# A change to a kernel

A Trainium2 kernel in Tile. Each change is traced through the code before it is run; then its result is given, and at the end why.

## The inputs

From the reference program:

~~~python
D_MODEL = 1024
BATCH = 1
SEQ = 256
DEPTH = 2
N_MIXERS = 2
HEAD_DIM = 64
N_HEADS = D_MODEL // HEAD_DIM
N_RWKV = (DEPTH + 1) // 2
N_MOBA = DEPTH // 2
DECAY_LORA = max(32, int(round(1.8 * D_MODEL ** 0.5 / 32)) * 32)
AAA_LORA = max(32, int(round(1.8 * D_MODEL ** 0.5 / 32)) * 32)
GATE_LORA = max(32, int(round(0.6 * D_MODEL ** 0.8 / 32)) * 32)
GN_EPS = HEAD_DIM * 1e-5
MOBA_BLOCK = 256
MOBA_TOPK = 3
Q_CHUNK = 128
ROPE_THETA = 10000.0
D_FF = -(-8 * D_MODEL // (3 * 256)) * 256
ALPHA = (2 * DEPTH) ** 0.25
BETA = (8 * DEPTH) ** -0.25
LN_EPS = 1e-5
kernel_name = 'rwkv7_moba_deepnorm_hybrid'
_drawn_inputs = setup_inputs
def setup_inputs(seed: int = 0) -> dict:
    key = jax.random.key(seed)
    ks = iter(jax.random.split(key, 32))
    C, H, N, F = D_MODEL, N_HEADS, HEAD_DIM, D_FF
    nrm = lambda shape, s: jax.random.normal(next(ks), shape, jnp.float32) * s
    return {
        'x': nrm((BATCH, SEQ, C), 1.0),
        'rwkv_mu': jax.random.uniform(next(ks), (N_RWKV, 6, C), jnp.float32),
        'rwkv_w_rkv': nrm((N_RWKV, 3, C, C), C ** -0.5),
        'rwkv_w0': jax.random.uniform(next(ks), (N_RWKV, C), jnp.float32, -5.0, 0.5),
        'rwkv_w1': nrm((N_RWKV, C, DECAY_LORA), C ** -0.5),
        'rwkv_w2': nrm((N_RWKV, DECAY_LORA, C), 0.5 * DECAY_LORA ** -0.5),
        'rwkv_a0': nrm((N_RWKV, C), 0.1),
        'rwkv_a1': nrm((N_RWKV, C, AAA_LORA), C ** -0.5),
        'rwkv_a2': nrm((N_RWKV, AAA_LORA, C), 0.5 * AAA_LORA ** -0.5),
        'rwkv_g1': nrm((N_RWKV, C, GATE_LORA), C ** -0.5),
        'rwkv_g2': nrm((N_RWKV, GATE_LORA, C), GATE_LORA ** -0.5),
        'rwkv_k_k': 0.85 + nrm((N_RWKV, C), 0.05),
        'rwkv_k_a': 1.0 + nrm((N_RWKV, C), 0.05),
        'rwkv_r_k': nrm((N_RWKV, H, N), 0.1),
        'rwkv_gn_g': 1.0 + nrm((N_RWKV, C), 0.05),
        'rwkv_gn_b': nrm((N_RWKV, C), 0.02),
        'rwkv_w_o': nrm((N_RWKV, C, C), BETA * C ** -0.5),
        'moba_w_qkv': nrm((N_MOBA, C, 3 * C), C ** -0.5),
        'moba_w_o': nrm((N_MOBA, C, C), BETA * C ** -0.5),
        'ffn_w_in': nrm((DEPTH, C, 2 * F), C ** -0.5),
        'ffn_w_down': nrm((DEPTH, F, C), BETA * F ** -0.5),
        'ln_mix_g': 1.0 + nrm((DEPTH, C), 0.05),
        'ln_mix_b': nrm((DEPTH, C), 0.02),
        'ln_ffn_g': 1.0 + nrm((DEPTH, C), 0.05),
        'ln_ffn_b': nrm((DEPTH, C), 0.02),
    }
def setup_inputs(seed=0):
    import zlib
    import numpy as np
    out = dict(_drawn_inputs(seed))
    spreads = {}
    factors = {'rwkv_w1': 8.0,
     'rwkv_w2': 8.0,
     'rwkv_a0': 6.288,
     'rwkv_k_k': 8.0,
     'rwkv_k_a': 5.326,
     'rwkv_gn_g': 6.049,
     'rwkv_gn_b': 8.0}
    for name, (base, spread) in spreads.items():
        noise = np.random.default_rng([zlib.crc32(name.encode()), seed]).standard_normal(out[name].shape)
        drawn = base * np.exp(spread * noise) if base else spread * noise
        out[name] = __import__('jax').numpy.asarray(drawn.astype(out[name].dtype))
    for name, factor in factors.items():
        out[name] = (out[name] * factor).astype(out[name].dtype)
    return out
~~~

## The kernel

This version passes the check below. Parts that the changes do not touch are left out, as marked.

~~~python
import math
from contextlib import ExitStack
import concourse.bass as bass
import concourse.tile as tile
from concourse import mybir
from concourse._compat import with_exitstack
F32 = mybir.dt.float32
F32R = mybir.dt.float32r
AF = mybir.ActivationFunctionType
ALU = mybir.AluOpType
AX = mybir.AxisListType
PSUM = bass.MemoryType.PSUM
D = 1024
T = 256
H = 16
HD = 64
KT = D // 128
FF = 2816
NJ = FF // 128
C = 64
NC = T // C
ALPHA = 4.0 ** 0.25
LN_EPS = 1e-5
GN_EPS = HD * 1e-5
DEC = math.exp(-0.5)
# ... lines 26 to 35 stand in the diff
MARGIN = 0.9
FILLS = (2, 2, 2, 2, 1, 1, 1, 1)
FILLI = (0, 0, 0, 0)
FREE = 8
LAG = 2
KPS = 4
W2AT = 1
SELAT = 5
SPLITR = True
LATE = 0.93
FENCE = True
GQ = -1
GW = "T"
HELD = 0
RING = True
CUTS = (tuple(slice(*x) for x in ((0, 512), (512, 1024))), tuple(slice(*x) for x in ((0, 512), (512, 1024))),
        tuple(slice(*x) for x in ((512, 1024), (0, 512))))
OFF = ('ka', 'kb1', 'xxv')
MIXR = 'dve'
MIXA = "dve"
BON = 'pool'
BONW = 'g'
ORDERED = False
PL = {'wo0': [0, 1, 2, 3, 4, 5, 6, 7, 8, 9, 10, 11], 'qkv': [0, 1, 2, 3, 4, 5, 6, 7], 'wo1': [4, 5, 6, 7], 'v': [0, 1, 2, 3, 4, 5, 6, 7], 'in1': [2, 3]}
LD = {}
MIXV = 'dve'
MIXG = 'pool'
def LEADS(specs):
    res, n = {}, {}
    for i, x in enumerate(specs):
        k = n[x[0]] = n.get(x[0], -1) + 1
        if x[0] in LD:
            a, b, c = LD[x[0]]
            if a <= k < b:
                res[i] = c
    return res
def POOLED(specs):
    res, n = set(), {}
    for i, x in enumerate(specs):
        k = n[x[0]] = n.get(x[0], -1) + 1
        if k in PL.get(x[0], ()):
            res.add(i)
    return res
MU, W0, A0, KK, KA, RK, GNG, GNB = 0, 48, 56, 64, 72, 80, 88, 96
ORDER = mybir.DependencyInfo(mybir.DependencyClass.NoSync, mybir.DependencyReason.DATA)
class Stream:
    def __init__(self, engines, wp, slot, specs, I, gates):
# ... lines 83 to 85 left out
        self.wp, self.slot, self.specs, self.I, self.gates = wp, slot, specs, I, gates
        self.nl = self.nu = 0
        self.raw, self.sp, self.freed, self.done, self.ring = {}, {}, {}, {}, []
        self.split = [Event() for _ in specs]
        self.used = [Event() for _ in range(len(specs) + 1)]
    def load(self, upto):
        while self.nl < len(self.specs) and (self.nl < upto or self.specs[self.nl][1] == "native"):
            i = self.nl
            name, kind, a, b, rows, src = self.specs[i]
            if kind == "native":
                raw = self.slot([1024], f"nat{i}")
            else:
                raw = self.wp.tile([128, 1024], F32, tag="raw", name=f"raw{i}", bufs=RAW)
# ... lines 99 to 106 left out
    def run(self):
        for i, (name, kind, a, b, rows, src) in enumerate(self.specs):
# ... lines 109 to 119 left out
            hl = []
            for t in ("hi", "lo")[:1 if kind in ("stack", "cast") else 2]:
                if kind in ("keep", "cast"):
                    x = self.slot([1024], f"{t}{i}", F32R)
                else:
                    x = self.wp.tile([128, 1024], F32R, tag=t, name=f"{t}{i}", bufs=SPL)
                hl.append(x[:rows, :a * b].rearrange("p (a b) -> p a b", a=a))
# ... lines 127 to 248 left out
class Engine:
    def __init__(self, tc, eng, name, clk):
        self.tc, self.eng, self.name, self.clk, self.last, self.held = tc, eng, name, clk, None, None
    def __getattr__(self, op):
        f = getattr(self.eng, op)
        def call(*args, **kw):
            ins = f(*args, **kw).ins
            self.clk.charge(self.name, op, args, kw)
            if op != "dma_start":
                held = self.last if self.clk.ordered else self.held
                if held is not None:
# ... lines 260 to 268 left out
class Issue:
    def __init__(self, clk):
        self.clk, self.now, self.parts, self.n = clk, 0.0, [], 0
    def add(self, rank, gen, thin=False):
        self.parts.append([rank, self.n, 0.0, gen, self.clk.floor, thin])
        self.n += 1
    def reach(self, ev, *aps):
        ev.t = max(self.now, self.clk.ready(*aps))
# ... lines 277 to 283 left out
    def when(self, y):
# ... lines 285 to 290 left out
        return self.clk.ready(*(y if isinstance(y, (tuple, list)) else (y,)))
    def run(self):
        while self.parts:
            self.now = max(self.now, self.clk.free.get("PE", 0.0))
            known = [(t, p) for t, p in ((self.when(p[2]), p) for p in self.parts) if t is not None]
            self.now = max(self.now, min(t for t, _ in known))
            ready = [(t, p) for t, p in known if t <= self.now]
            low = self.clk.low(self.now)
            t, part = min(ready, key=lambda x: (low and x[1][5], x[1][0], x[1][1]))
            part[4] = self.clk.floor = max(part[4], t)
            try:
                part[2] = next(part[3])
            except StopIteration:
                self.parts.remove(part)
def weight_specs(a):
    specs = []
    def s1(name, key, idx, kind="split", cols=128):
        specs.append((name, kind, KT, cols, 128, a[key][idx]))
    def s2(name, key, cb, kind="split"):
        for q in range(4):
            specs.append((name, kind, 2, 512, 128, a[key][cb * 4 + q]))
    def ffn(i):
        for n in range(2 * FIRST):
            specs.append((f"in{i}", "split", 4, 256, 128, a[f"w_if{i}"][n]))
        for j in range(FIRST, NJ):
            for u in range(2):
                s1(f"in{i}", f"w_in{i}", (j - FIRST) * 2 + u)
            if LAG <= j < NJ - TAIL + LAG:
                specs.append((f"down{i}", "split", 1, 1024, 128, a[f"w_dn{i}"][j - LAG]))
        for j in range(NJ - TAIL, NJ):
            specs.append((f"down{i}", "keep", 1, 1024, 128, a[f"w_dn{i}"][j]))
    for p in range(KT):
        s1("k", "w_k", p, "native" if p < 2 else "split")
        if p == W2AT:
            for n in range(2):
                specs.append(("w2", "keep", 1, 1024, 128, a["w_2"][n]))
        if p == SELAT:
            specs.append(("sel", "cast", KT, 128, 48, a["selT"]))
    for p in range(KT):
        s1("r", "w_r", p)
# ... lines 331 to 340 left out
    for n, cb in enumerate((0, 2, 4, 1, 3, 5)):
        s2("qkv", "w_qkv", cb, "keep" if n == 0 else "split")
    for q in range(4):
        for cb in range(2):
# ... lines 345 to 348 left out
def trunk(ctx, tc, a, out):
# ... lines 350 to 353 left out
    const = ctx.enter_context(tc.tile_pool(name="const", bufs=1))
    wp = ctx.enter_context(tc.tile_pool(name="wp", bufs=2))
    sm = ctx.enter_context(tc.tile_pool(name="sm", bufs=2))
    tp = ctx.enter_context(tc.tile_pool(name="tp", bufs=NSLOT))
    pp = ctx.enter_context(tc.tile_pool(name="pp", bufs=8, space=PSUM))
    l0 = ctx.enter_context(ExitStack())
    early = ctx.enter_context(ExitStack())
    ep = early.enter_context(tc.tile_pool(name="ep", bufs=8))
    uid = [0]
    def nm(s):
        uid[0] += 1
        return f"{s}{uid[0]}"
    def bank(name):
        return pp.tile([128, 512], F32, tag="ps", name=nm(name))
    def slot(shape, name, dtype=F32):
        return tp.tile([128] + shape, dtype, tag="t4", name=nm(name))
    def early_slot(shape, name, dtype=F32):
        return ep.tile([128] + shape, dtype, tag="e4", name=nm(name))
    def half_slot(name, dtype=F32):
        return sm.tile([128, 2, T], dtype, tag="w2", name=nm(name), bufs=6)
    I = Issue(clk)
    E = {}
    def ev(name):
        return E.setdefault(name, Event())
    W = Stream((sync, act, dve, pool), wp, slot, weight_specs(a), I, {"wo0": ev(GW), **({"qkv": ev(f"hs0{NJ - 1 - GQ}")} if GQ >= 0 else {})})
    for i in range(2):
        at = [n for n, x in enumerate(W.specs) if x[0] == f"in{i}"][0]
        nxt = [n for n in range(at + 2 * FIRST, len(W.specs)) if W.specs[n][1] == "split"]
        for n in range(2 * FIRST):
            W.hold[nxt[n]] = ev(f"held{i}{n}")
    def mm(ps, lhsT, rhs, start, stop, **kw):
        pe.matmul(ps, lhsT, rhs, start=start, stop=stop, **kw)
    def tr(ps, src):
        pe.transpose(ps, src, ident)
    def table(fn, after):
        t = sm.tile([128, 1], F32, tag="tbl", name=nm("tbl"))
        act.activation(t, after, fn, bias=eps_ln, scale=0.0)
# ... lines 391 to 406 left out
    w1a1 = slot([KT, 128], "w1a1")
# ... lines 408 to 414 left out
    dve.tensor_scalar(ommu, vec[:, 0:48], -1.0, 1.0, ALU.mult, ALU.add)
    omka = const.tile([128, 8], F32, name="omka")
    dve.tensor_scalar(omka, vec[:, KA:KA + 8], -1.0, 1.0, ALU.mult, ALU.add)
    selrk = const.tile([128, KT, 2], F32, name="selrk")
    def pieces(new=slot):
        return [(new([4, T], "xhi", F32R), new([4, T], "xlo", F32R)) for _ in range(2)]
    def split(hi, lo, src, done=None, eng=dve):
        yield src
        act.copy(out=hi, in_=src)
        yield hi
        eng.tensor_tensor(lo, src, hi.bitcast(F32), ALU.subtract)
        if done is not None:
# ... lines 427 to 434 left out
    def c4(x):
        return x.rearrange("p a (c t) -> p a c t", c=NC)
# ... lines 437 to 440 left out
    def mm_s1(ps, w, xs, name=None):
        n = 0
        for k in range(KT):
            if name is not None and k % 2 == 0:
                yield ev(f"{name}{k // 2}")
            xh, xl = xs[k // 4]
            for ww, xx in ((w[0], xh), (w[1], xh), (w[0], xl)):
                mm(ps, ww[:, k, :], xx[:, k % 4, :], start=(n == 0), stop=(n == 3 * KT - 1))
# ... lines 449 to 451 left out
    def mm_s2(ps, w, xs, k0, half, first, last):
        n = 0
        for kk in range(2):
            xh, xl = xs[(k0 + kk) // 4]
            k = (k0 + kk) % 4
            for ww, xx in ((w[0], xh), (w[1], xh), (w[0], xl)):
                mm(ps, xx[:, k, TOK[half]], ww[:, kk, :], start=(first and n == 0), stop=(last and n == 5))
                n += 1
    def load_gb(g_, b_):
        res = []
        for src in (g_, b_):
            t = slot([D], "gb")
            act.dma_start(t, bass.AP(tensor=src.tensor, offset=src.offset, ap=[[0, 128], [1, D]]))
            res.append(t)
        return res
    def turn(src, q, name):
        ps = bank(name)
        for k in range(4):
            tr(ps[:, k * 128:(k + 1) * 128], src[:, (q * 4 + k) * 128:(q * 4 + k + 1) * 128])
        return ps.rearrange("p (k t) -> p k t", k=4)
    def layer_norm(hps, x, gb, cuts, done):
        g, b = gb
        st = sm.tile([128, 3, 6], F32, tag="lnst", name=nm("lnst"))
        for n, sl in enumerate(cuts):
            h = hps[sl.start // 512][:, sl.start % 512:sl.start % 512 + sl.stop - sl.start]
            yield h
            dve.scalar_tensor_tensor(x[:, sl], x[:, sl], ALPHA, h, ALU.mult, ALU.add)
            dve.bn_stats(st[:, n, :], x[:, sl])
        mv = sm.tile([128, 2], F32, tag="lnmv", name=nm("lnmv"))
        dve.bn_aggr(mv, st[:, :len(cuts), :])
        rs = sm.tile([128, 1], F32, tag="lnrs", name=nm("lnrs"))
        yield mv
        act.activation(rs, mv[:, 1:2], AF.Sqrt, bias=eps_ln, scale=1.0)
        dve.scalar_tensor_tensor(x[:, :512], x[:, :512], mv[:, 0:1], g[:, :512], ALU.subtract, ALU.mult)
        yield rs
        dve.reciprocal(rs, rs)
        for cb in range(2):
            sl = slice(cb * 512, cb * 512 + 512)
            if cb == 1:
                dve.scalar_tensor_tensor(x[:, sl], x[:, sl], mv[:, 0:1], g[:, sl], ALU.subtract, ALU.mult)
            dve.scalar_tensor_tensor(x[:, sl], x[:, sl], rs, b[:, sl], ALU.mult, ALU.add)
            done(cb)
            yield 0.0
    def norm_and_turn(ev_in, hps, x, gb, xs, half, done, cuts):
        yield ev_in
        fin = count(2, lambda: I.reach(done, xs[0][1][:, :, TOK[half]], xs[1][1][:, :, TOK[half]]))
        def turned(q):
            def part():
                yield x[:, q * 512:(q + 1) * 512]
                v = turn(x, q, "tr")
                I.add(1, split(xs[q][0][:, :, TOK[half]], xs[q][1][:, :, TOK[half]], v, done=fin))
            I.add(1, part())
        yield from layer_norm(hps, x, gb, cuts, turned)
    mixed = {}
    xx = [slot([4, T], "xx") for _ in range(2)]
    def shifts():
        for u in range(4):
            q, o = u // 2, (u % 2) * 2
            yield xT[q][:, o:o + 2, :]
            pool.tensor_tensor(xx[q][:, o:o + 2, :], xT[q][:, o:o + 2, 0:T], xT[q][:, o:o + 2, 1:T + 1], ALU.subtract)
    raws = {}
    def mix(rank, name, n, new=None, first=False, eng=dve):
        xs = mixed[name] = pieces(new) if new is not None else [slot([4, T], "mix") for _ in range(2)]
        left = count(4, lambda: I.reach(ev(name), *(p for x in xs for p in (x if new is not None else (x,)))))
        def fin(u):
            I.reach(ev(f"{name}{u}"), *(x[:, (u % 2) * 2:(u % 2) * 2 + 2, :] for x in (xs[u // 2] if new is not None else xs[u // 2:u // 2 + 1])))
            left()
        def part(u):
            q, o = u // 2, (u % 2) * 2
            m = half_slot("mx") if new is not None else xs[q][:, o:o + 2, :]
            mus = [vec[:, MU + n * 8 + u * 2 + k:MU + n * 8 + u * 2 + k + 1] for k in range(2)]
            x0, x1, d = xT[q][:, o:o + 2, 0:T], xT[q][:, o:o + 2, 1:T + 1], xx[q][:, o:o + 2, :]
            yield x1
            if first:
                for k in range(2):
                    i = n * 8 + u * 2 + k
                    act.activation(m[:, k, :], x1[:, k, :], AF.Copy, scale=ommu[:, i:i + 1])
                yield m
                for k in range(2):
                    dve.scalar_tensor_tensor(m[:, k, :], x0[:, k, :], mus[k], m[:, k, :], ALU.mult, ALU.add)
            else:
                yield ev("xx")
                if eng is dve:
                    yield I.idle("DVE")
                if eng is pool:
                    i = MU + n * 8 + u * 2
                    pool.tensor_tensor(m, d, vec[:, i:i + 2, None].to_broadcast([128, 2, T]), ALU.mult)
                    pool.tensor_tensor(m, m, x1, ALU.add)
                else:
                    for k in range(2):
                        dve.scalar_tensor_tensor(m[:, k, :], d[:, k, :], mus[k], x1[:, k, :], ALU.mult, ALU.add)
# ... lines 543 to 545 left out
            if new is not None:
# ... lines 547 to 561 left out
        ps = bank("lora")[:, :T]
# ... lines 563 to 594 left out
        hi, lo = (x[:, 0, :] for x in lora2[n])
# ... lines 596 to 619 left out
    AR = [slot([2, NC, 2, C], "AR") for _ in range(4)]
# ... lines 621 to 632 left out
        for hf in range(2):
# ... lines 634 to 647 left out
        ps = bank("rnT")
        pool.tensor_tensor(rnT, scanm[:48], scanm[:48], ALU.subtract)
        yield ev("w22")
        for hf in range(2):
            tr(ps[:16, TOK[hf]], rn[:, hf * 16:hf * 16 + 16])
        yield ps[:16, :T]
        act.copy(out=rnT[:16], in_=ps[:16, :T])
# ... lines 655 to 657 left out
    def weigh(u):
# ... lines 659 to 663 left out
        for j in range(2):
            p = u * 2 + j
            on("ka").tensor_scalar(w[:, j, :], av[g][:, o + j, :], vec[:, KA + p:KA + p + 1], omka[:, p:p + 1],
                              ALU.mult, ALU.add)
        for j, x in enumerate(ksrc[u]):
            js = slice(0, 2) if len(ksrc[u]) == 1 else j
            dve.tensor_tensor(kg[g][:, o:o + 2, :][:, js], x, w[:, js], ALU.mult)
# ... lines 671 to 673 left out
        for hp in range(2):
            r = HALF[hp]
            on(f"kb{hp}").tensor_tensor(KB[u][r, :, :, hp, :], c4(kg[g][r, o:o + 2, :]), c4(Gi[g][r, o:o + 2, :]), ALU.mult)
        yield I.idle("DVE")
        on("av").tensor_tensor(av[g][:, o:o + 2, :], av[g][:, o:o + 2, :], Gi[g][:, o:o + 2, :], ALU.mult)
        I.reach(ev(f"kd{u}"), KB[u], av[g][:, o:o + 2, :])
    SC = SCh = None
    BKt = [slot([2, 2, NC, C], "BKt") for _ in range(4)]
    KB = [slot([2, NC, 2, C], "KB") for _ in range(4)]
    sb = const.tile([128, 2, 16], F32, name="sb")
    rk = {}
    def keys(q):
        g, o = q // 2, (q % 2) * 2
        yield ev("rn")
        rb = bank("rb")
        for j in range(2):
            mm(rb[:, j * T:(j + 1) * T], lora2[2][0][:, q * 2 + j, :], rnT, True, True)
        kk = kkr[g][:, o:o + 2, :]
        yield rb
        dve.tensor_tensor(kk, kk, a2(rb), ALU.mult)
        yield ev(f"G{g}")
        for j in range(2):
            dve.scalar_tensor_tensor(AR[q][:, j, :, 0, :], kkr[g][:, o + j, :].rearrange("p (c t) -> p c t", c=NC),
                                     -1.0, G[g][:, o + j, :, 0:C], ALU.mult, ALU.mult)
        yield ev(f"kd{q}")
        for hp in range(2):
            r = HALF[hp]
            on(f"kk{hp}").tensor_tensor(KB[q][r, :, :, 1 - hp, :], c4(kkr[g][r, o:o + 2, :]), c4(av[g][r, o:o + 2, :]), ALU.mult)
        I.reach(ev(f"kb{q}"), KB[q], AR[q][:, :, :, 0, :])
    def receptance(q, ps):
# ... lines 704 to 707 left out
        dve.tensor_tensor(AR[q][:, :, :, 1, :], c4(r), G[g][:, o:o + 2, :, 1:C + 1], ALU.mult)
        I.reach(ev(f"ar{q}"), AR[q][:, :, :, 1, :])
# ... lines 710 to 712 left out
        dve.tensor_tensor(rk[q], r, kg[g][:, o:o + 2, :], ALU.mult)
        I.reach(ev(f"rk{q}"), rk[q])
    def scores(q):
        yield ev(f"kb{q}")
        yield ev(f"ar{q}")
        yield ev("SC")
        fin = count(4, lambda: I.reach(ev(f"sc{q}"), SC[:, :, q * 2:q * 2 + 2]))
        def done(j, hp, ps):
            dve.tensor_tensor(SC[:, hp, q * 2 + j], ps.rearrange("p (c t) -> p c t", c=NC),
                              mask[:, None, :].to_broadcast([128, NC, 128]), ALU.mult)
            fin()
        for j in range(2):
            for hp in range(2):
                rs = HALF[hp]
                ps = bank("sc")
                for c in range(NC):
                    mm(ps[:, c * 128:(c + 1) * 128], KB[q][rs, j, c].rearrange("p o t -> p (o t)"),
                       AR[q][rs, j, c].rearrange("p o t -> p (o t)"), True, True)
                I.after(ps, done, j, hp, ps)
                yield 0.0
    def transposed(q):
# ... lines 734 to 745 stand in the diff
            yield ev(f"rk{q}")
            for hf in range(2):
                for j in range(2):
                    p = q * 2 + j
                    mm(ps[:, hf * 16 + p * 2:hf * 16 + p * 2 + 2], rk[q][:, j, TOK[hf]], selrk[:, p, :], True, True)
        yield ps[:, :32]
        act.copy(out=sb, in_=ps[:, :32].rearrange("p (a h) -> p a h", a=2))
# ... lines 753 to 756 left out
    def inverse():
        LT, TT, TN = slot([32, 32], "LT"), slot([32, 32], "TT"), slot([32, 32], "TN")
        tmp = sm.tile([128, 256], F32, tag="tmp", name="tmp", bufs=1)
# ... lines 760 to 762 left out
        for q in range(1, 4):
            yield ev(f"sc{q}")
# ... lines 765 to 771 left out
        for j in range(31):
            n, m = j + 1, 31 - j
            c = 0 if n <= 8 or not SPLITR else 8 if n <= 16 else 16
            for step in range(2):
                for r0, r1 in ((0, c), (c, n)) if c else ((0, n),):
                    t3 = tmp[:, r0 * m:r1 * m].rearrange("p (a b) -> p a b", a=r1 - r0)
                    if step == 0:
                        dve.tensor_tensor(t3, LT[:, j:j + 1, j + 1:].to_broadcast([128, r1 - r0, m]),
                                          TT[:, r0:r1, j:j + 1].to_broadcast([128, r1 - r0, m]), ALU.mult)
# ... lines 781 to 783 left out
        nps, tps = [bank("n1") for _ in range(2)], [bank("t21") for _ in range(2)]
        for hp in range(2):
            I.add(4, merge(hp, TN, nps, tps), True)
        for hp in range(2):
# ... lines 788 to 798 left out
    ready = count(4, lambda: I.reach(ev("T"), SC))
    def merge(hp, TN, nps, tps):
        r = 64 * (1 - hp)
        lo, hi = slice(r, r + 32), slice(r + 32, r + 64)
        parts = [(q, slice(q * 16, q * 16 + 16)) for q in range(2)]
        yield ev(f"TN{hp}")
        for q, hs in parts:
            for i in range(16):
                mm(nps[q][hi, i * 32:(i + 1) * 32], blk(hp, 0, 1)[:, q * 16 + i, :], TN[lo, q * 16 + i, :], True, True)
            I.after(nps[q][hi], lambda q, hs: act.copy(out=TN[hi, hs, :], in_=nps[q][hi].rearrange("p (h s) -> p h s", h=16)), q, hs)
        yield from fill(FILLI[hp])
        yield ev(f"back1{hp}")
        def done(q, hs):
            act.copy(out=blk(hp, 0, 1)[:, hs, :], in_=tps[q][lo].rearrange("p (h s) -> p h s", h=16))
            ready()
        for q, hs in parts:
            yield TN[hi, hs, :]
            for i in range(16):
                mm(tps[q][lo, i * 32:(i + 1) * 32], TN[hi, q * 16 + i, :], blk(hp, 1, 1)[:, q * 16 + i, :], True, True)
            I.after(tps[q][lo], done, q, hs)
        yield from fill(FILLI[2 + hp])
    vt = [slot([D], "v") for _ in range(2)]
    UV = [slot([2, KT, HD], "UV") for _ in range(NC)]
    yt = [slot([H, HD], "y") for _ in range(2)]
    filled = [0]
    def fill(n=1):
        for _ in range(n):
# ... lines 826 to 831 left out
    def recurrence():
        S, zs, sp, fins = [None, None], [None, None], [None, None], {}
        group = [(f, i, f * 4 + i, slice(i * 64, (i + 1) * 64)) for f in range(2) for i in range(4)]
        def each(f):
            for i in range(4):
                for hp in range(2):
                    yield i, f * 4 + i, slice(i * 64, (i + 1) * 64), hp, HALF[hp], HALF[1 - hp]
        def z_done(f, z):
            zs[f] = sm.tile([128, 4, HD], F32, tag="zs", name=nm("zs"))
            act.copy(out=zs[f], in_=z[:, :256].rearrange("p (h d) -> p h d", h=4))
# ... lines 842 to 853 stand in the diff
            for hp, cp in ((0, dve.tensor_copy), (1, act.copy)):
                ur = HALF[1 - hp]
                cp(out=UV[c][ur, hp, f * 4:f * 4 + 4, :], in_=u[ur, :256].rearrange("p (h d) -> p h d", h=4))
            I.reach(ev(f"u{f}"), UV[c][:, :, f * 4:f * 4 + 4, :])
        def step_u(f, c):
            yield ev(f"zs{f}")
            u = bank("u")
            for i, p, ds, hp, vr, ur in each(f):
                mm(u[ur, ds], SC[ur, hp, p, c, 0:64], zs[f][ur, i, :], True, True)
            E[f"u{f}"] = Event()
            I.after(u[:, :256], u_done, f, c, u)
        def s_done(f, c, s):
# ... lines 866 to 878 stand in the diff
            for i, p, ds, hp, vr, ur in each(f):
                mm(s[vr, ds], BKt[p // 2][:, p % 2, hp, c, :], UV[c][:, hp, p, :], True, True)
            E[f"S{f}"] = Event()
            I.after(s[:, :256], s_done, f, c, s)
        def y_done(f, c, y):
            y3 = yt[c // 2].rearrange("p (h a) d -> p a h d", a=2)
            for hp in range(2):
                act.copy(out=y3[HALF[c % 2], hp, f * 4:f * 4 + 4], in_=y[HALF[hp], :256].rearrange("p (h d) -> p h d", h=4))
            fins[f, c // 2]()
        def step_y(f, c, Sc):
# ... lines 889 to 891 left out
            y = bank("y")
            for i, p, ds, hp, vr, ur in each(f):
                if c > 0:
                    mm(y[vr, ds], AR[p // 2][vr, p % 2, c, 1, :], Sc[vr, i, :], start=True, stop=False)
                mm(y[vr, ds], SC[:, hp, p, c, 64:128], UV[c][:, hp, p, :], start=(c == 0), stop=True)
            I.after(y[:, :256], y_done, f, c, y, rank=1)
        yield ev("T")
        for hp in range(2):
            yield ev(f"back0{hp}")
        old = [None, None]
        for c in range(NC):
            for f in range(2):
                g, e = 1 - f, c - 1 + f
                if c > 0:
                    yield ev(f"S{f}")
                old_f = S[f]
# ... lines 908 to 910 left out
                if 0 <= e < NC - 1:
# ... lines 912 to 917 left out
        yield from step_y(1, NC - 1, old[1])
    gT, Q = [slot([4, T], "gT") for _ in range(2)], [slot([4, T], "Q") for _ in range(2)]
    def bonus():
        yield ev("sb")
        yield ev(BONW)
        for hf in range(2):
# ... lines 924 to 926 left out
            for f in range(2):
                hs = slice(f * 8, f * 8 + 8)
# ... lines 929 to 931 left out
                beng.tensor_tensor(v3[:, hs], v3[:, hs], sb[:, hf, hs, None].to_broadcast([128, 8, HD]), ALU.mult)
            yield ev("g")
            for q in range(2):
# ... lines 935 to 938 left out
                for k in range(4):
                    i = GNB + q * 4 + k
                    dve.scalar_tensor_tensor(Q[q][:, k, TOK[hf]], v[:, k, :], vec[:, i:i + 1], gT[q][:, k, TOK[hf]],
                                             ALU.add, ALU.mult)
                yield Q[q][:, :, TOK[hf]]
                gs, i = gT[q][:, :, TOK[hf]], GNG + q * 4
                pool.tensor_tensor(gs, gs, vec[:, i:i + 4, None].to_broadcast([128, 4, 128]), ALU.mult)
                I.reach(ev(f"Q{hf}{q}"), Q[q][:, :, TOK[hf]], gs)
# ... lines 947 to 953 left out
        for h0 in range(0, 8, 4):
# ... lines 955 to 992 left out
    def v_part(ps, w, hf, q, kks=(0, 1)):
# ... lines 994 to 999 left out
        act.copy(out=vt[hf][:, cb * 512:(cb + 1) * 512], in_=ps)
# ... lines 1001 to 1012 left out
        act.copy(out=hgs[:rows, n * 2, :], in_=x)
# ... lines 1014 to 1020 left out
        act.copy(out=gT[u // 2][:, (u % 2) * 2:(u % 2) * 2 + 2, :], in_=a2(ps))
        if u == 3:
            I.reach(ev("g"), *gT)
    def dense0():
# ... lines 1025 to 1058 left out
        scp = l0.enter_context(tc.tile_pool(name="scp", bufs=1))
        SC = scp.tile([128, 2, KT, NC, 128], F32, name="SC")
        SCh = SC.rearrange("p a h c t -> p a (h c) t")
        I.reach(ev("SC"))
        yield ev("xv")
        mix(3, "xg", 5, eng=dict(pool=pool, dve=dve)[MIXG])
        ps = [bank("v") for _ in range(2)]
# ... lines 1066 to 1070 left out
        for hf in range(2):
            I.after(ps[hf], v_done, hf, 0, ps[hf])
        yield ev("xg")
        for n, rows in enumerate((128, 96)):
            w = yield from W.get("g1")
            ps = bank("g1")
            for k in range(KT):
                mm(ps[:rows, :T], w[:, k, :], mixed["xg"][k // 4][:, k % 4, :], start=(k == 0), stop=(k == KT - 1))
# ... lines 1079 to 1084 left out
        for u in range(4):
            ps = bank("g")
            for j in range(2):
                p = u * 2 + j
                for n, (ww, xx_) in enumerate(((g2[0][0], hgs[:, 0, :]), (g2[0][1], hgs[:, 0, :]), (g2[0][0], hgs[:, 1, :]),
                                               (g2[1][0], hgs[:96, 2, :]))):
                    mm(ps[:, j * T:(j + 1) * T], ww[:, 0, p * 128:(p + 1) * 128], xx_, start=(n == 0), stop=(n == 3))
                yield 0.0
            I.after(ps, g_done, u, ps)
        ws = []
        for _ in range(4):
            ws.append((yield from W.get("v")))
        n = 0
        for hf in range(2):
            ps = bank("v")
            for q in range(4):
                for kk in range(2):
# ... lines 1102 to 1104 left out
                    v_part(ps, ws[q], hf, q, (kk,))
# ... lines 1106 to 1110 left out
        xtok = [slot([D], "xtok") for _ in range(2)]
        for hf in range(2):
            act.dma_start(xtok[hf], a["x"][0, TOK[hf], :])
        gb = load_gb(a["ln_mix_g"][0], a["ln_mix_b"][0])
        xn = pieces()
        res = [[None] * 2 for _ in range(2)]
        kept = []
        for hf in range(2):
            res[hf] = [bank("o") for _ in range(2)]
# ... lines 1120 to 1122 left out
            for cb, q in todo:
                yield ev(f"xy{hf}{q // 2}")
                if (hf, cb) == (1, 1):
                    w = kept[q]
                else:
                    w = yield from W.get("wo0")
                    if cb == 1:
                        kept.append(w)
                mm_s2(res[hf][cb], w, xs0, q * 2, hf, q == 0, q == 3)
                yield 0.0
            I.add(1, norm_and_turn(ev(f"h0{hf}"), res[hf], xtok[hf], gb, xn, hf, ev(f"x1{hf}"), CUTS[1] if hf == 0 else CUTS[2]))
            I.reach(ev(f"h0{hf}"), *res[hf])
        return xn, xtok
    def ffn(i, xs, evs, finish):
        hs, acc = {}, [[None] * 2 for _ in range(2)]
        fp = pools["fp"]
        def hidden(j, ps):
            yield ps
            sg = fp.tile([128, T], F32, tag="silu", name=nm("silu"))
            act.activation(sg, ps[:, 0:T], AF.Silu)
            yield sg
            dve.tensor_tensor(sg, sg, ps[:, T:2 * T], ALU.mult)
            hh, hl = (fp.tile([128, T], F32R, tag=t, name=nm(t), bufs=max(TAIL, LAG + 1) + 1) for t in ("hh", "hl"))
            yield from split(hh, hl, sg)
            hs[j] = (hh, hl)
            I.reach(ev(f"hs{i}{j}"), hl)
            if j == NJ - 1:
                act.fence()
                dve.fence()
                table(AF.Sqrt, hh.bitcast(F32)[:, 0:1])
        def down(j, w, hf, cuts=(slice(0, 512), slice(512, 1024))):
            hh, hl = hs[j]
            n = 0
            for ww, xx in ((w[0], hh), (w[1], hh), (w[0], hl)):
                for sl in cuts:
                    c0 = sl.start % 512
                    mm(acc[hf][sl.start // 512][:, c0:c0 + sl.stop - sl.start], xx[:, TOK[hf]], ww[:, 0, sl],
                       start=(j == 0 and n == 0), stop=(j == NJ - 1 and n == 2))
                n += 1
        first = [slot([FIRST, T], "hf", F32R) for _ in range(2)]
        for j in range(FIRST):
            hs[j] = [x[:, j, :] for x in first]
        def hidden_half(hf, ps):
            v = ps.rearrange("p (j u c) -> p u j c", u=2, c=128)
            yield ps
            sg = sm.tile([128, FIRST, 128], F32, tag="w2", name=nm("sg"), bufs=6)
            act.activation(sg, v[:, 0], AF.Silu)
            yield sg
            dve.tensor_tensor(sg, sg, v[:, 1], ALU.mult)
            yield sg
            t = bank("ht")[:, :FIRST * 128]
            for j in range(FIRST):
                tr(t[:, j * 128:(j + 1) * 128], sg[:, j, :])
            hh, hl = (x[:, :, TOK[hf]] for x in first)
            yield from split(hh, hl, t.rearrange("p (j t) -> p j t", j=FIRST))
            if hf == 1:
                for j in range(FIRST):
                    I.reach(ev(f"hs{i}{j}"), hl)
        ws = []
        for hf in range(2):
            ps = bank("gn")[:, :FIRST * 256]
            for n in range(2 * FIRST):
                if hf == 0:
                    ws.append((yield from W.get(f"in{i}")))
# ... lines 1187 to 1190 left out
                for k in range(4):
                    xh, xl = xs[q]
                    for ww, xx in ((ws[n][0], xh), (ws[n][1], xh), (ws[n][0], xl)):
                        mm(ps[:, j * 256:(j + 1) * 256], xx[:, k, TOK[hf]], ww[:, k, :],
# ... lines 1195 to 1198 left out
                yield 0.0
            I.add(1, hidden_half(hf, ps))
        for j in range(FIRST, NJ):
            ps = bank("gu")
            for u in range(2):
                w = yield from W.get(f"in{i}")
                yield from mm_s1(ps[:, u * T:(u + 1) * T], w, xs)
            I.add(1, hidden(j, ps))
            if j == FIRST:
                for hf in range(2):
                    for cb in range(2):
                        acc[hf][cb] = bank("acc")
            if LAG <= j < NJ - TAIL + LAG:
                w = yield from W.get(f"down{i}")
                yield ev(f"hs{i}{j - LAG}")
                for hf in range(2):
                    down(j - LAG, w, hf)
        ws = []
        for _ in range(TAIL):
            ws.append((yield from W.get(f"down{i}")))
        for hf in range(2):
            for sl in CUTS[0]:
                for n in range(TAIL):
                    yield ev(f"hs{i}{NJ - TAIL + n}")
                    down(NJ - TAIL + n, ws[n], hf, (sl,))
            finish(hf, acc[hf])
    att = {}
    def rope(ps, dst, hf, done):
        fp = pools["fp"]
        yield ps
        v = ps.rearrange("p (h d) -> p h d", h=8)
        m = fp.tile([128, 2, 8, HD], F32, tag="ro", name=nm("ro"))
        dve.tensor_tensor(m[:, 0], v, att["cos"][:, hf, None, :].to_broadcast([128, 8, HD]), ALU.mult)
        for s in range(2):
            dve.tensor_tensor(m[:, 1, :, s * 32:(s + 1) * 32], v[:, :, (1 - s) * 32:(2 - s) * 32],
                              att["sin"][:, hf, None, s * 32:(s + 1) * 32].to_broadcast([128, 8, 32]), ALU.mult)
# ... lines 1235 to 1239 left out
        act.copy(out=dst[:, :, TOK[hf]], in_=t)
        I.reach(done, dst[:, :, TOK[hf]])
    def head(h):
        fp = pools["fp"]
        p, hp = h // 2, h % 2
        g, o, rs = p // 4, p % 4, HALF[hp]
# ... lines 1246 to 1250 left out
        ps = bank("att")
        qT, kT = att["q"][g], att["k"][g]
        mm(ps[:, 0:128], qT[rs, o, 0:128], kT[rs, o, 0:128], True, True)
        mm(ps[:, 128:384], qT[rs, o, 128:256], kT[rs, o, :], True, True)
        yield ps[:, :384]
        s = fp.tile([128, 384], F32, tag="sc", name=nm("sc"), bufs=4)
        dve.scalar_tensor_tensor(s, ps[:, :384], SCALE, att["causal"], ALU.mult, ALU.add)
        mx = sm.tile([128, 2], F32, tag="nmx", name=nm("nmx"), bufs=4)
        sums = sm.tile([128, 2], F32, tag="sums", name=nm("sums"), bufs=4)
        parts = ((0, slice(0, 128)), (1, slice(128, 384)))
        for i, sl in parts:
            dve.tensor_reduce(mx[:, i:i + 1], s[:, sl], AX.X, ALU.max, negate=True)
        yield mx
        for i, sl in parts:
            act.activation(s[:, sl], s[:, sl], AF.Exp, bias=mx[:, i:i + 1], scale=1.0, accum_out=sums[:, i:i + 1])
# ... lines 1266 to 1269 left out
        for i, sl in parts:
            dve.tensor_scalar(s[:, sl], s[:, sl], sums[:, i:i + 1], None, ALU.mult)
        yield s
        tp_ = bank("ptr")
# ... lines 1274 to 1276 left out
        pt = fp.tile([128, 384], F32, tag="pt", name=nm("pt"), bufs=4)
        act.copy(out=pt, in_=tp_[:, :384])
        yield pt
        if hp == 0:
            att[p] = bank("pv")
# ... lines 1282 to 1284 left out
        mm(po[rs, 0:256], va[0][:, h * 64:(h + 1) * 64], pt[:, 0:256], start=True, stop=False, skip_group_check=True)
        mm(po[rs, 128:256], va[1][:, h * 64:(h + 1) * 64], pt[:, 256:384], start=False, stop=True,
# ... lines 1287 to 1293 left out
    def dense1(xs, xtok):
        fp = pools["fp"]
        cs1 = fp.tile([128, 640], F32, tag="cs1", name="cs1", bufs=1)
# ... lines 1297 to 1300 left out
        gb = load_gb(a["ln_mix_g"][1], a["ln_mix_b"][1])
        att["q"], att["k"] = [slot([4, T], "qT") for _ in range(2)], [slot([4, T], "kT") for _ in range(2)]
        va = att["v"] = [slot([D], "va") for _ in range(2)]
# ... lines 1304 to 1306 left out
        def va_done(cb, ps, hf):
            act.copy(out=va[hf][:, cb * 512:(cb + 1) * 512], in_=ps)
# ... lines 1309 to 1316 left out
        for n, cb in enumerate((0, 2, 4, 1, 3, 5)):
            ps = [bank("qkv") for _ in range(2)]
            if n == 0:
                ws = []
                for _ in range(4):
                    ws.append((yield from W.get("qkv")))
                for hf in range(2):
                    yield ev(f"x2{hf}")
                    for q in range(4):
                        mm_s2(ps[hf], ws[q], xs, q * 2, hf, q == 0, q == 3)
# ... lines 1327 to 1337 left out
        res = [[bank("o") for _ in range(2)] for _ in range(2)]
        ws = {}
        def out_part(hf, q, cb):
            mm_s2(res[hf][cb], ws[q, cb], ats, q * 2, hf, q == 0, q == 3)
        for q in range(4):
            for p in (2 * q, 2 * q + 1):
                yield ev(f"ats{p}")
            for cb in range(2):
                ws[q, cb] = yield from W.get("wo1")
                for hf in range(2 if q < HELD else 1):
                    out_part(hf, q, cb)
                    yield 0.0
        xn = pieces()
        for hf in range(2):
            I.add(1, norm_and_turn(ev(f"h1{hf}"), res[hf], xtok[hf], gb, xn, hf, ev(f"x3{hf}"), CUTS[1]))
            if hf == 1:
                for cb in range(2):
                    for q in range(HELD, 4):
                        out_part(hf, q, cb)
                        yield 0.0
            I.reach(ev(f"h1{hf}"), *res[hf])
        return xn
    pools = {}
    def dense():
        xs, xtok = yield from dense0()
        clk.ordered = False
        l0.close()
        pools["fp"] = ctx.enter_context(tc.tile_pool(name="fp", bufs=2))
        gb = load_gb(a["ln_ffn_g"][0], a["ln_ffn_b"][0])
        xn = pieces()
        def finish0(hf, ps):
            I.add(1, norm_and_turn(ev(f"f0{hf}"), ps, xtok[hf], gb, xn, hf, ev(f"x2{hf}"), CUTS[0]))
            I.reach(ev(f"f0{hf}"), *ps)
        yield from ffn(0, xs, [ev("x10"), ev("x11")], finish0)
        xs = yield from dense1(xn, xtok)
        gb1 = load_gb(a["ln_ffn_g"][1], a["ln_ffn_b"][1])
        def last(hf, ps):
            def store(cb):
                for n in range(2):
                    sl = slice(cb * 512 + n * 256, cb * 512 + n * 256 + 256)
                    (sync, act)[n].dma_start(out[0, TOK[hf], sl], xtok[hf][:, sl])
            yield from layer_norm(ps, xtok[hf], gb1, CUTS[0], store)
        yield from ffn(1, xs, [ev("x30"), ev("x31")], lambda hf, ps: I.add(1, last(hf, ps)))
    def start():
        mix(0, "xk", 2, early_slot, True)
        yield from shifts()
        I.reach(ev("xx"), *xx)
        mix(2, "xr", 0, early_slot, eng=dict(pool=pool, dve=dve)[MIXR])
        yield ev("xr")
        for p in range(KT):
            pool.tensor_scalar(selrk[:, p, :], sel2, vec[:, RK + p:RK + p + 1], None, ALU.mult)
# ... lines 1389 to 1405 left out
    for hf in range(2):
# ... lines 1407 to 1413 left out
def _constants():
# ... lines 1415 to 1421 left out
    scan = np.broadcast_to((np.arange(T) % C != 0).astype(f), (128, T))
# ... lines 1423 to 1478 left out
~~~

## The check

Each version is built for the chip and then run in the instruction-level simulator with its race detector on. The run must end, and the outputs must be finite and agree with the reference within bounds. A version can fail by a data race, a semaphore race, a deadlock, NaN or inf, wrong values, a read of memory that it has not written, or a refusal by the build. The simulator fills memory that was never written with NaN and refuses most reads of bytes that still belong to an earlier tile. Tile gives a tile its slot at its first write; tiles of one tag take their slots in the order in which the code first writes them, while other ready work may be reordered; a deadlock over slots is found when the kernel is built. The race detector takes semaphore waits and drains, with what follows from them, as order. Queue order serves between TensorE's matmuls and transposes, except in the row-tile case below; on another engine it does not order a compute instruction's write after an earlier compute instruction's read, whatever the distance. It also counts as data races, when nothing orders them, two engines on one PSUM bank and 32-partition quadrant, reads included; two matmuls from different row tiles of one tiling mode into one bank and quadrant; and two Pool instructions in which different Q7 cores both read or both write the same 16 partitions, the cores being counted from each operand's start partition. A wait on an engine's compute instruction covers its earlier compute instructions. Most reads of SBUF or PSUM bytes last written under another tensor's name are refused, padding included.

## Change 1, to the kernel above

~~~diff
--- before.py
+++ after.py
@@ -26,10 +26,11 @@
 SCALE = HD ** -0.5
 HALF = (slice(0, 64), slice(64, 128))
 TOK = (slice(0, 128), slice(128, 256))
-NSLOT = 25
+NSLOT = 24
+AZW = "hg1"
 RAW, SPL = 3, 4
 FIRST = 2
-TAIL = 4
+TAIL = 5
 AHEAD = 0.2
 INFLIGHT = 3
 TICK, WARM = 10.24 / 3, 3060
@@ -734,12 +735,26 @@
         yield ev(f"sc{q}")
         def done(j, ps):
             act.copy(out=BKt[q][:, j].rearrange("p a c t -> p c a t"), in_=ps.rearrange("p (c a t) -> p c a t", c=NC, a=2))
+        I.add(6, stacked(q))
         for j in range(2):
             ps = bank("bkt")
             for c in range(NC):
                 tr(ps[:, c * 128:(c + 1) * 128], KB[q][:, j, c].rearrange("p o t -> p (o t)"))
             I.after(ps, done, j, ps)
             yield 0.0
+    AZ = {}
+    def stacked(q):
+        yield ev(f"sc{q}")
+        yield BKt[q]
+        yield ev(AZW)
+        AZ[q] = slot([2, 2, NC, C], "AZ")
+        for hp in range(2):
+            vr, ur = HALF[hp], HALF[1 - hp]
+            act.copy(out=AZ[q][vr, :, hp, 1:], in_=SC[vr, hp, q * 2:q * 2 + 2, 1:, 0:64])
+            yield AZ[q][vr, :, hp, 1:]
+            pool.tensor_copy(out=AZ[q][ur, :, hp, 1:], in_=AR[q][vr, :, 1:, 0, :])
+            yield AZ[q][ur, :, hp, 1:]
+        I.reach(ev(f"AZ{q}"), AZ[q][:, :, :, 1:])
     def bonus_sums():
         ps = bank("bonus")
         for q in range(4):
@@ -842,12 +857,14 @@
             I.reach(ev(f"zs{f}"), zs[f])
         def step_z(f, c):
             if c > 0:
-                yield S[f]
+                yield ev(f"AZ{2 * f + 1}")
+                yield UV[c][:, :, f * 4:f * 4 + 4, :]
             z = bank("z")
             for i, p, ds, hp, vr, ur in each(f):
-                mm(z[ur, ds], SC[vr, hp, p, c, 0:64], UV[c][vr, hp, p, :], start=True, stop=(c == 0))
-                if c > 0:
-                    mm(z[ur, ds], AR[p // 2][vr, p % 2, c, 0, :], S[f][vr, i, :], start=False, stop=True)
+                if c == 0:
+                    mm(z[ur, ds], SC[vr, hp, p, c, 0:64], UV[c][vr, hp, p, :], True, True)
+                else:
+                    mm(z[ur, ds], AZ[p // 2][:, p % 2, hp, c, :], UV[c][:, hp, p, :], True, True)
             E[f"zs{f}"] = Event()
             I.after(z[:, :256], z_done, f, z)
         def u_done(f, c, u):
@@ -866,13 +883,15 @@
             Sn = sm.tile([128, 4, HD], F32, tag=f"S{f}", name=nm("S"))
             sv = s[:, :256].rearrange("p (a d) -> p a d", a=4)
             gc = GC[:, f * 4:f * 4 + 4, c:c + 1].to_broadcast([128, 4, HD])
-            if c == 0:
-                dve.tensor_tensor(Sn, sv, gc, ALU.mult)
-            else:
+            if c > 0:
                 dve.tensor_tensor(Sn, sv, S[f], ALU.add)
-                dve.tensor_tensor(Sn, Sn, gc, ALU.mult)
+                sv = Sn
+            for hp in range(2):
+                vr, ur = HALF[hp], HALF[1 - hp]
+                dve.tensor_tensor(UV[c + 1][ur, hp, f * 4:f * 4 + 4, :], sv[vr], gc[vr], ALU.mult)
+            (dve if c == 0 else pool).tensor_tensor(Sn, sv, gc, ALU.mult)
             S[f] = Sn
-            I.reach(ev(f"S{f}"), Sn)
+            I.reach(ev(f"S{f}"), UV[c + 1][:, :, f * 4:f * 4 + 4, :])
         def step_s(f, c):
             yield ev(f"u{f}")
             s = bank("s")
~~~

### Trace

1. The diff, in order.
 - Constants: `NSLOT` goes 25→24, `AZW = "hg1"` is added, and `TAIL` goes 4→5. These touch tag `t4`, the "keep" specs of `down{i}`, and the `hh`/`hl` bufs.
 - `transposed(q)` adds part `stacked(q)` at rank 6. It takes slot `AZ[q]` (tag `t4`, [128,2,2,4,64]), filled by ScalarE from `SC` and by Pool from `AR`.
 - `step_z`: for c>0, one K=128 matmul of `AZ` and `UV[c]` replaces two K=64 matmuls in bank `z`.
 - `s_done`: DVE writes the scaled state to `UV[c+1][ur]`. For c>0 Pool makes the final `Sn`. Event `S{f}` now names `UV[c+1]`.

2. Space. One `t4` slot is 1040 fp32, or 4,160 bytes per partition, so `NSLOT` frees 4,160 bytes. `bufs=max(TAIL, LAG + 1) + 1` goes from max(4,3)+1=5 to max(5,3)+1=6. Tags `hh` and `hl` are [128,256] fp32, 1 KiB each, so fp grows by 2 KiB. The sum falls by about 2 KiB in the FFN phase and by about 4 KiB while `scp` lives. No space refusal follows.

3. Does `TAIL` = 5 break the FFN's indices? Specs: streamed `down` covers LAG ≤ j < 22-5+2 = 19, giving weights j-LAG = 0..16. Kept weights are j = 17..21. `ffn` uses the same condition `LAG <= j < NJ - TAIL + LAG`, then TAIL gets, with `down(NJ - TAIL + n, ...)` for 17..21. All 22 occur once. `start=(j == 0 and n == 0)` is in the stream and `stop` is at j=21. The h tiles for j=17..21 are five live pairs within six bufs.

4. Do the FFN's kept weights exhaust 24 slots? Five specs with hi and lo make 10. Beside them are xs 4, xtok 2, gb 2 and `first` 2, for 20. `xn` adds 4 at the norm, for 24, although xs and `first` are past their last reads by then. Prefetched `qkv` "keep" tiles (8) can push `xn` to wait for `down` tiles. Those are released by the hf=1 `down` matmuls, which read `hs` and weights only, never `xn`. The transposes before them write a bank, not `xn`. No cycle follows.

5. Do the four AZ slots exhaust the layer-0 pool? Long-lived tiles are AR 4, BKt 4, AZ 4, UV 4, gT 2, Q 2 and yt 2, for 22. Besides them stand vt 2 and LT/TT/TN 3 at earlier times. LT and TT end with the inverse, and TN with `merge`; neither reads AZ or a later tile. KB ends at the transposes, before `yield BKt[q]` passes. The `hg1` gate puts AZ after the xg matmuls, freeing that mix. `wo0` is gated by "T", after the inverse. The complete order rests on left-out lines (UV and vt writes), so some slot risk stays, but the printed lines close no cycle.

6. AZ contents. For hp=0, vr=0..63 and ur=64..127. `AZ[q][vr,:,0,1:]` takes `SC[vr,0,2q:2q+2,1:,0:64]`, [64,2,3,64] on both sides. `AZ[q][ur,:,0,1:]` takes `AR[q][vr,:,1:,0,:]`, also [64,2,3,64]. hp=1 swaps the halves. Index c=0 is never written; does anything read it? `step_z` uses AZ only in the else branch, c=1..3. Every byte read is written under the name AZ.

7. Does `merge` overwrite the SC rows that AZ copies? It uses r=64*(1-hp) and writes `blk(hp,0,1)` on rows `lo`, inside ur. AZ reads vr of the same hp, so the inverse and the copy touch different rows. `step_u` still reads `SC[ur,...]`.

8. Algebra. Formerly z = SC[vr]ᵀ·UV[c][vr] + AR[vr]ᵀ·S[vr]. Now the contraction runs over 128 rows: vr carries SC and V, ur carries AR and whatever stands in `UV[c][ur,hp]`. `s_done(c-1)` writes `UV[c][ur,hp,f*4:f*4+4] = sv[vr]*gc[vr]`, which is S[vr] moved across. The product is equal. The last call is e=NC-2=2 by `if 0 <= e < NC - 1`, so c+1=3 stays in range.

9. Does u overwrite the state in `UV[c][ur]` before z reads it? `u_done` is issued after `step_u`, which reads `zs`, copied from z. Tile tracks the overlap, and the data chain z→zs→u→UV orders it anyway. `step_s` and `step_y` read UV after `u{f}`, so they see u, not the state. Conversely the state's write into `UV[c+1]` is issued before `step_z(c+1)` because `yield ev(f"S{f}")` precedes it.

10. `step_z` waits only for `AZ{2f+1}`, while p=4f..4f+3 also uses AZ[2f]. Can AZ[2f] lag? Both parts have rank 6, wait for the same `hg1`, and ties go to the smaller n, the earlier q. The Issue clock shapes issue order only; once issued, Tile adds the real waits. The lower q finishes first on the printed rule, well before c=1, given that the left-out spawn order follows q.

11. Operand legality. The DVE multiply has at c=0 one PSUM input (`sv[vr]`) and one SBUF, and at c>0 two SBUF inputs both starting at vr. The shifted output matches the half-swapping copies in `y_done`. Pool gets `Sn` only for c>0, where `sv = Sn` is SBUF; c=0 with PSUM stays on DVE. That respects the Trainium skill's PSUM page, by which GpSimd cannot touch PSUM.

12. PSUM z. At c=0 the K=64 matmuls use row tiles 0 and 64 but write opposite halves, so different quadrants. At c>0 all use 128 rows, and each column range is closed with start and stop True, so no has_written accumulation is left.

13. Pool cores. `tensor_copy` into `AZ[ur]` counts cores 0-3 on partitions 64-127 for hp=0, while 128-wide Pool instructions put cores 4-7 there. The GPSIMD page of the Trainium skill warns that consecutive Pool instructions are no barrier between cores. Before: xg's Pool mix feeds g1 matmuls and the `hg1` evacuation. AZ's slot is probably released by such readers, but the wait itself is unseen. After: bonus's 128-wide multiply comes at or after `g`, with no printed data link to the AZ copies. The kernel's own `kb1`, if `on` sends it to Pool, is a half-range instruction among 128-wide ones with equally little visible link. That suggests waits exist in left-out lines or Tile, but does not prove it. This stays open as a possible race.

14. In `s_done`, Pool's in-place `Sn` follows DVE reads and writes of the same tile, and the next chunk's DVE add reads it; Tile's cross-engine waits cover both.

15. No step found a certain fault. The riskiest accesses are AZ's half-shifted Pool copies and the slot order around AZ. The values close through `UV[c + 1][ur, hp, ...] = sv[vr]*gc[vr]`, issued before `step_z` by event `S{f}`. The forecast is a pass, with a Pool-core race first and a slot deadlock second among the alternatives.

Verdict before the run: it passes the check (chance of passing: 66 in 100).

### Result

The version deadlocked.

~~~text
DeadlockException: Deadlock detected!
Tile TN60_165 (needed by I-1425, InstStreamTranspose from kernel.py::256) is waiting for a slot of tag 't4' of pool 'tp' (bufs=24); all of that tag's slots are held by AR19_119, AR20_120, AR21_121, AR22_122, AZ167_1343, AZ168_1345, AZ169_1347, AZ170_1349, BKt23_125, BKt24_126, BKt25_127, BKt26_128, TT59_164, UV33_136, UV34_137, UV35_138, UV36_139, gT39_142, v31_134, v32_135, xhi122_868, xhi124_870, xlo123_869, xlo125_871.
Tile hi31_1516 (needed by I-1591, InstTensorCopy from kernel.py::256) is waiting for a slot of tag 'hi' of pool 'wp' (bufs=4); all of that tag's slots are held by hi27_1298, hi28_1321, hi29_1351, hi30_1440.
Tile raw34_1608 (needed by I-1609, InstDMACopy from kernel.py::256) is waiting for a slot of tag 'raw' of pool 'wp' (bufs=3); all of that tag's slots are held by raw31_1331, raw32_1395, raw33_1514.
If the tiles on a line above must be live at the same time, raise bufs= for their tag or give some of them another tag.
  line 1494, in kernel: with tile.TileContext(nc) as tc:
~~~

## Trying a fix

The `t4` line counts 4 AR, 4 AZ, 4 BKt, 4 UV, 2 v, 1 gT, 1 TT and 4 xhi/xlo: all 24. TN60, first written by the inverse's closing transpose, gets none. The x pieces are likely those of xv, still needed by the second half of v. The AZ tiles appear because `yield ev(AZW)` with `AZW = "hg1"` opens before TN is written, and they stay live until the last `step_z`, which needs `ev("T")`, which needs `merge` and so TN. That is the cycle; the hi and raw lines are other waits, likely behind it. A repair can keep AZ from taking slots before TN has had its turn. `T` is the event at which both merges are done, and nothing before it reads AZ, so the gate is the place.

~~~diff
--- before.py
+++ after.py
@@ -28,5 +28,5 @@
 TOK = (slice(0, 128), slice(128, 256))
 NSLOT = 24
-AZW = "hg1"
+AZW = "T"
 RAW, SPL = 3, 4
 FIRST = 2
~~~

Without AZ the message's holders are 20; TN and the second gT make 22 of 24. After `T`, TT and TN are gone, so AR, BKt, UV, v, gT and x leave room for exactly four AZ tiles. Then `yt` and `Q` need slots that only the x pieces can give. If the second half of v is partly a filler in the recurrence, a later cycle over `t4` shows, which is the main risk. Chance of passing: 46 in 100.

The patched version passed the check.

The run confirms that the `T` gate cures the slot cycle; the patched version was not run on a chip. It keeps `NSLOT = 24`, `TAIL = 5` and the stacked matmul, and gives up filling AZ during the inverse. The forecast's "slots that only the x pieces can give" is too strong: `UV[0]` is last read at c=0 and then frees one too. No later cycle appeared; linking the x pieces to v guessed at left-out lines.

## Why change 1 failed

The rule comes from the check and the message: a tile takes its slot at its first write, tiles of one tag are first written in code order, and a cycle over slots is refused at the build. Tiles held for a later phase must therefore not take so many slots that an earlier phase, on which their release depends, finds none.

Before the change no AZ tile existed, `NSLOT` was 25, and the former `step_z` read `AR` and `S[f]` in place. AR, BKt and UV were held for the recurrence as well, but the inverse still found its slots beside them.

With the gate at `T`, all four `ready()` calls in `merge` precede the first AZ write.

On a chip. The build stops while the instructions are being ordered, so no program exists and nothing reaches a chip.

The trace in hindsight. Step 5 went wrong. It listed "LT/TT/TN 3 at earlier times" and ended "the printed lines close no cycle". It asked whether the inverse reads AZ; the question was whether TN's slot waits on AZ's release. `yield ev("T")` in `recurrence` and `ready()` in `merge` show that AZ's release waits on TN, and nothing printed orders `hg1` after `TN`. Its list of 22 also left out the input of the "v" matmuls, which `dense0` issues after g and which is probably the message's xhi/xlo.

Step 15 ranked a Pool-core race above the slot deadlock. The failing build stopped before step 13's Pool copies or step 10's single `AZ{2f+1}` wait could be tested. The patched version keeps both, with the copies moved after `T`, and passed, so the check found no race in them there. It does not test them at the `hg1` gate. It also built with `TAIL = 5`, so step 4's FFN slot risk did not come true.

To carry over. When a change adds tiles to a full slot tag, compare the event that gates their first write with the event that lets them be freed. If a tile first written between the two needs the same tag and stands on the path to the freeing event, count the slots held at that moment.
